# A change to a kernel

A Trainium2 kernel in raw Bass. Each change is traced through the code before it is run; then its result is given, and at the end why.

## The inputs

From the reference program:

~~~python
D_MODEL = 1024
BATCH = 1
SEQ = 512
DEPTH = 1
CHUNK = 64
SSD_HEADS = 8
SSD_HEAD_DIM = 64
SSD_WIDTH = SSD_HEADS * SSD_HEAD_DIM
SSD_GROUPS = 2
SSD_STATE = 128
CONV_WIDTH = 4
XBC_WIDTH = SSD_WIDTH + 2 * SSD_GROUPS * SSD_STATE
HGRN_HEADS = 4
HGRN_HEAD_DIM = 128
HGRN_WIDTH = HGRN_HEADS * HGRN_HEAD_DIM
HGRN_BLOCK = 32
MIX_WIDTH = SSD_WIDTH + HGRN_WIDTH
IN_WIDTH = SSD_WIDTH + XBC_WIDTH + SSD_HEADS + 4 * HGRN_WIDTH
N_EXPERT_GROUPS = 4
EXPERTS_PER_GROUP = 4
N_EXPERTS = N_EXPERT_GROUPS * EXPERTS_PER_GROUP
TOP_K = 2
EXPERT_DIM = 256
EPS = 1e-6
kernel_name = "hymba_ssd_hgrn2_hmoe_trunk"
_drawn_inputs = setup_inputs
def setup_inputs(seed: int = 0) -> dict:
    key = jax.random.key(seed)
    ks = jax.random.split(key, 24)
    f32 = jnp.float32
    nrm = lambda k, shp, sc: jax.random.normal(k, shp, f32) * sc
    dt0 = jnp.exp(jax.random.uniform(ks[5], (DEPTH, SSD_HEADS), f32, math.log(1e-3), math.log(1e-1)))
    return {
        "x": nrm(ks[0], (BATCH, SEQ, D_MODEL), 1.0),
        "norm_mix_w": 1.0 + nrm(ks[1], (DEPTH, D_MODEL), 0.02),
        "w_in": nrm(ks[2], (DEPTH, D_MODEL, IN_WIDTH), D_MODEL ** -0.5),
        "conv_w": nrm(ks[3], (DEPTH, CONV_WIDTH, XBC_WIDTH), CONV_WIDTH ** -0.5),
        "conv_b": nrm(ks[4], (DEPTH, XBC_WIDTH), 0.02),
        "dt_bias": dt0 + jnp.log(-jnp.expm1(-dt0)),
        "a_log": jnp.log(jax.random.uniform(ks[6], (DEPTH, SSD_HEADS), f32, 1.0, 16.0)),
        "d_skip": 1.0 + nrm(ks[7], (DEPTH, SSD_HEADS), 0.1),
        "ssd_norm_w": 1.0 + nrm(ks[8], (DEPTH, SSD_WIDTH), 0.02),
        "hgrn_lb_logits": nrm(ks[9], (DEPTH, HGRN_WIDTH), 0.1),
        "hgrn_norm_w": 1.0 + nrm(ks[10], (DEPTH, HGRN_WIDTH), 0.02),
        "w_out": nrm(ks[11], (DEPTH, MIX_WIDTH, D_MODEL), MIX_WIDTH ** -0.5),
        "norm_ffn_w": 1.0 + nrm(ks[12], (DEPTH, D_MODEL), 0.02),
        "router_group": nrm(ks[13], (DEPTH, D_MODEL, N_EXPERT_GROUPS), D_MODEL ** -0.5),
        "router_expert": nrm(ks[14], (DEPTH, D_MODEL, N_EXPERTS), D_MODEL ** -0.5),
        "w_gate": nrm(ks[15], (DEPTH, N_EXPERTS, D_MODEL, EXPERT_DIM), D_MODEL ** -0.5),
        "w_up": nrm(ks[16], (DEPTH, N_EXPERTS, D_MODEL, EXPERT_DIM), D_MODEL ** -0.5),
        "w_down": nrm(ks[17], (DEPTH, N_EXPERTS, EXPERT_DIM, D_MODEL), EXPERT_DIM ** -0.5),
        "final_norm_w": 1.0 + nrm(ks[18], (D_MODEL,), 0.02),
    }
def setup_inputs(seed=0):
    import zlib
    import numpy as np
    out = dict(_drawn_inputs(seed))
    spreads = {}
    factors = {'ssd_norm_w': 3.103, 'hgrn_norm_w': 3.097, 'norm_ffn_w': 2.897, 'final_norm_w': 2.906}
    for name, (base, spread) in spreads.items():
        noise = np.random.default_rng([zlib.crc32(name.encode()), seed]).standard_normal(out[name].shape)
        drawn = base * np.exp(spread * noise) if base else spread * noise
        out[name] = __import__('jax').numpy.asarray(drawn.astype(out[name].dtype))
    for name, factor in factors.items():
        out[name] = (out[name] * factor).astype(out[name].dtype)
    return out
~~~

## The kernel

This version passes the check below. Parts that the changes do not touch are left out, as marked.

~~~python
from contextlib import ExitStack
import concourse.bass as bass
from concourse import mybir
ALU = mybir.AluOpType
ACT = mybir.ActivationFunctionType
AX_X = mybir.AxisListType.X
F32 = mybir.dt.float32
F32R = mybir.dt.float32r
BF16 = mybir.dt.bfloat16
F16 = mybir.dt.float16
I32 = mybir.dt.int32
U32 = mybir.dt.uint32
P = 128
UNIT = 2048
EPS = 1e-6
BLK = 32
NEG = -1e30
NO_SLOT = 2048
LN_TERMS = (13, 11, 9, 7, 5, 3)
class Chain:
    def __init__(self, eng, sem):
        self.eng, self.sem, self.n = eng, sem, 0
    def mark(self, ins):
        self.n += 1
        ins.then_inc(self.sem, 1)
        return self.n
    def link(self, ins):
        self.mark(ins)
        self.eng.wait_ge(self.sem, self.n)
    def sync(self, n=None):
        self.eng.wait_ge(self.sem, self.n if n is None else n)
def trunk(nc, x, norm_mix_w, w_units, w_dt, conv_w, conv_b, dt_bias, a_log, d_skip, ssd_norm_w, hgrn_lb_logits,
          hgrn_norm_w, norm_ffn_w, w_cols, w_router, w_gate_up, w_down, final_norm_w, out):
    _, T, D = x.shape
    TT = T // P
    KD = D // P
    CONV = conv_w.shape[1]
    SH = dt_bias.shape[1]
    SW = ssd_norm_w.shape[1]
    XBC = conv_w.shape[2]
    SP = SW // SH
    HW = hgrn_norm_w.shape[1]
    HH = HW // P
    GS = 2
    HPG = SH // GS
    GW = SW // GS
    MT = (SW + HW) // P
    NE = w_gate_up.shape[0]
    G = w_router.shape[1] // KD - NE
    EG = NE // G
    FE = w_gate_up.shape[3] // KD
    assert T == 512 and D == 1024 and XBC == SW + 2 * GS * P and HPG * P == 512 and FE == 256
    UC = UNIT // KD
# ... lines 54 to 69 left out
    def evacuated(g):
        who = groups[g][1]
        return who, sum(w == who for _, w in groups[:g + 1])
# ... lines 73 to 83 left out
    U = unit_no
# ... lines 85 to 98 left out
    CONSTS = 6
    RAW = 3
    SPL = 2
    WSETS = 3
    HGB = 4
    HROW = D + 4
    NL = G + NE
    YB = 4
    with ExitStack() as ctx:
        def sb(name, shape, dt=F32):
            return ctx.enter_context(nc.sbuf_tensor(name, shape, dt))
        def sem(name):
            return ctx.enter_context(nc.semaphore(name))
        raw = sb("raw", [P, RAW, UNIT])
        wh = sb("wh", [P, SPL, UNIT], F32R)
        wl = sb("wl", [P, SPL, UNIT], F32R)
# ... lines 115 to 118 left out
        X = Xf[:, 0:TT * D].rearrange("p (t n) -> p t n", t=TT)
# ... lines 120 to 146 left out
        def part(n):
            a = ofs[0]
            ofs[0] += n
            return arena[:, a:a + n]
        W = HH * P
# ... lines 152 to 166 left out
        S = part(W)
# ... lines 168 to 171 left out
        E = arena[:, conv0:conv0 + SH * P]
# ... lines 173 to 178 left out
        raw_a = [raw[:, 0, :], raw[:, 1, :]]
        raw_b = [raw[:, 2, :], part(UNIT)]
        raw_c = [part(UNIT)]
# ... lines 182 to 186 left out
        hg = [Xf[:, j * HROW:(j + 1) * HROW] for j in range(HGB)]
        ysb = [part(D) for _ in range(YB)]
# ... lines 189 to 193 left out
        sil = part(FE)
        hid = part(FE)
# ... lines 196 to 211 left out
        before = part(P // 2).bitcast(BF16)
# ... lines 213 to 217 left out
        pairs = [arena[:, a:a + 2 * D].rearrange("p (c n) -> p c n", c=2) for a in (0, 2 * D, 8 * D, 10 * D)]
        assert ofs[0] <= 22528
        wch, wcl = acth[:, 0:UNIT], actl[:, 0:UNIT]
        gth = [acth[:, UNIT + b * D:UNIT + (b + 1) * D] for b in range(2)]
        gtl = [actl[:, UNIT + b * D:UNIT + (b + 1) * D] for b in range(2)]
        bank = [ctx.enter_context(nc.psum_tensor(f"bank{i}", [P, 512], F32)) for i in range(8)]
        x_in = [sem(f"x_in{i}") for i in range(TT)]
# ... lines 225 to 320 left out
        gl_ok = sem("gl_ok")
        wha_ok = sem("wha_ok")
        whb_ok = sem("whb_ok")
        whc_ok = sem("whc_ok")
        wla_ok = sem("wla_ok")
        wlb_ok = sem("wlb_ok")
        wlc_ok = sem("wlc_ok")
        gu_a = sem("gu_a")
        gu_b = sem("gu_b")
        sil_ok = sem("sil_ok")
        hid_ok = sem("hid_ok")
        hid_tr = sem("hid_tr")
        hh_ok = sem("hh_ok")
        hl_ok = sem("hl_ok")
        dn = sem("dn")
        y0_ok = sem("y0_ok")
        y1_ok = sem("y1_ok")
# ... lines 338 to 345 left out
        pair_in = [[sem(f"pair_in{t}_{c}") for c in range(2)] for t in range(TT)]
        h2_dram = nc.dram_tensor("h2_dram", (T, HROW), F32, kind="Internal").ap()
        pairs_dram = nc.dram_tensor("pairs_dram", (2 * T, D), F32, kind="Internal").ap()
        AHEAD_DVE = ((gl_ok, 2), (hl_ok, 1), (hid_ok, 1), (y1_ok, 1))
        CAP = 112
        MOST = (T + CAP - 1) // CAP
        IN_SET = [(NE - w + WSETS - 1) // WSETS for w in range(WSETS)]
        PER_Y = NE // YB
        def later_rounds(eng, body):
            eng.wait_ge(routed, 1)
            n = eng.value_load(rounds[0:1, 0:1], min_val=1, max_val=MOST)
            with eng.If(n > 1):
                with eng.Fori(1, n) as r:
                    body(r, r * NE)
            return n
        def set_uses(r, e):
            return r * IN_SET[e % WSETS] + e // WSETS + 1
        def y_free(eng, r, e, first_round):
            if e >= YB or not first_round:
                eng.wait_ge(sca_out[e % YB], (r * PER_Y + e // YB) * 16)
        def front_src(u):
            kind, c = units[u]
            return w_units[((co if kind == "o" else 0) + c) // UC]
        def split_by(eng, u):
            if u in pool_units:
                eng.wait_ge(wlp_ok, pool_units.index(u) + 1)
            else:
                eng.wait_ge(wl_ok, u + 1 - sum(n < u for n in pool_units))
        block = ctx.enter_context(nc.Block())
        @block.sync
        def _(sp):
# ... lines 377 to 408 left out
            def load_a(e):
                sp.dma_start(raw_a[e % WSETS], w_gate_up[e, 0]).then_inc(ra_in[e % WSETS], 16)
            def load_b(e):
                sp.dma_start(raw_b[e % WSETS], w_gate_up[e, 1]).then_inc(rb_in[e % WSETS], 16)
            def load_c(e):
                sp.dma_start(raw_c[e % WSETS], w_down[e]).then_inc(rc_in[e % WSETS], 16)
            def sp_round(r, base, first_round=False):
                for e in range(WSETS if first_round else 0, NE + 1):
                    held = base + e - WSETS + 1 if e >= WSETS else base
                    if e < NE:
                        sp.wait_ge(wla_ok, held * 2)
                        load_a(e)
                    if e - 1 >= (WSETS if first_round else 0):
                        before_c = base + e - WSETS if e > WSETS else base
                        sp.wait_ge(wlc_ok, before_c * 2)
                        load_c(e - 1)
                    if e < NE:
                        sp.wait_ge(wlb_ok, held * 2)
                        load_b(e)
            load_c(0)
# ... lines 429 to 454 left out
        def _(pool):
# ... lines 456 to 480 left out
            gp.memset(reset[:, 1, :].rearrange("p (n c) -> p n c", c=P)[:, :, 0:1], 0.0).then_inc(const_ok, 1)
            pool.wait_ge(dtw_h, 1)
            gp.tensor_tensor(dtwl[:, :], dtw[:, :], dtwh[:, :].bitcast(F32), ALU.subtract).then_inc(dtw_l, 1)
            def split_unit(u):
                pool.wait_ge(wh_ok, u + 1)
                gp.tensor_tensor(wl[:, u % SPL, :], raw[:, u % RAW, :], wh[:, u % SPL, :].bitcast(F32),
                                 ALU.subtract).then_inc(wlp_ok, 1)
            def weigh_gate(n, j):
                pool.wait_ge(ev_dve, evacuated(unit_end[U["g"][n]] - 2 + j)[1])
                c, t2 = slice(n * UC, (n + 1) * UC), slice(2 * j, 2 * j + 2)
                gp.tensor_tensor(sg[:, t2, c], sg[:, t2, c],
                                 bc[:, SW + n * UC:SW + (n + 1) * UC].unsqueeze(1).broadcast_to([P, 2, UC]),
                                 ALU.mult).then_inc(gw_ok, 1)
            for u in range(SPL):
                split_unit(u)
            pool.wait_ge(mixw_in, 32)
            weigh_gate(0, 0)
            weigh_gate(0, 1)
            weigh_gate(1, 0)
            split_unit(n_in + 1)
            weigh_gate(1, 1)
            pool.wait_ge(yg_ok, TT)
            gp.memset(onesb, 1.0)
            gp.memset(before, 1.0)
# ... lines 505 to 517 left out
            gp.affine_select(out=before, in_=before, compare_op=ALU.is_ge, fill=0.0, base=-1, pattern=[[1, P]],
                             channel_multiplier=-1).then_inc(moe_mem, 1)
            def gather(base, e, first_round):
                j = e % HGB
                if e >= HGB:
                    pool.wait_ge(hid_ok, base + e - HGB + 2)
                elif first_round:
                    pool.wait_ge(tab_ok, 1)
                else:
                    pool.wait_ge(hid_ok, base + 1)
                pool.sem_inc(pool_tick, 1)
                gp.indirect_dma_start(hg[j][0:CAP, :], None, h2_dram,
                                      bass.IndirectOffsetOnAxis(ap=gix[0:CAP, e:e + 1], axis=0),
                                      bounds_check=T - 1, oob_is_err=False).then_inc(gat_in[j], 16)
            def split_a(step, e):
                b = e % WSETS
                for h in range(2):
                    c = slice(h * UNIT // 2, (h + 1) * UNIT // 2)
                    pool.wait_ge(wha_ok, step * 2 + (h + 1))
                    gp.tensor_tensor(wl[:, 0, c], raw_a[b][:, c], wh[:, 0, c].bitcast(F32),
                                     ALU.subtract).then_inc(wla_ok, 1)
            def scatter(r, base, e):
                j = e % YB
                pool.wait_ge(y0_ok, base + e + 2)
                pool.wait_ge(y1_ok, base + e + 2)
                if e == 0:
                    pool.wait_ge(tab_ok, r * 2 + 2)
                pool.sem_inc(pool_tick, 1)
                gp.indirect_dma_start(pairs_dram, bass.IndirectOffsetOnAxis(ap=six[0:CAP, e:e + 1], axis=0),
                                      ysb[j][0:CAP, :], None, bounds_check=2 * T - 1, oob_is_err=False)\
                    .then_inc(sca_out[j], 16)
            def pool_round(r, base, first_round=False):
                if not first_round:
                    pool.wait_ge(tab_ok, r * 2 + 1)
                for e in range(HGB):
                    gather(base, e, first_round)
                if not first_round:
                    split_a(base, 0)
                split_a(base + 1, 1)
                for e in range(NE):
                    if e + 2 < NE:
                        split_a(base + e + 2, e + 2)
                    if e + HGB < NE:
                        gather(base, e + HGB, first_round)
                    scatter(r, base, e)
            split_a(0, 0)
            pool.wait_ge(h2_st, 16 * (n_front - n_in + 1))
            gp.memset(Xf[:, :].rearrange("p (j n) -> p j n", j=HGB)[:, :, D:HROW], 0.0).then_inc(zero_ok, 1)
            pool.wait_ge(zero_ok, 1)
            pool_round(0, 0, True)
            later_rounds(pool, pool_round)
        def conv_at(jj):
            return cvx[:, jj % 2, :] if jj < 4 else bct[:, jj - 4, :]
        def h4(ap):
            return ap.rearrange("p (m s c) -> p m s c", s=2, c=BLK)
        @block.scalar
        def _(act):
# ... lines 575 to 577 left out
            def round_unit(u):
                act.wait_ge(raw_in[u % RAW], 16 * (u // RAW + 1))
                if u >= SPL:
                    act.wait_ge(grp, unit_end[u - SPL])
                sc.activation(wh[:, u % SPL, :], raw[:, u % RAW, :], ACT.Copy).then_inc(wh_ok, 1)
            def root(dst, sums, scale, e=0):
                return sc.activation(dst, sums, ACT.Sqrt, scale=scale, bias=eps[:, e:e + 1])
            def round_turned(done, tt, banks=None):
                for i in (2 * tt, 2 * tt + 1):
                    act.wait_ge(tr_ok, done + i + 1)
                    half = i % 2
                    src = bank[i if banks is None else banks[half]]
                    dst = acth[:, :].rearrange("p (k t) -> p k t", k=KD)[:, 4 * half:4 * half + 4, tt * P:(tt + 1) * P]
                    sc.activation(dst, src[:, :].rearrange("p (k t) -> p k t", k=4), ACT.Copy).then_inc(ah_ok, 1)
            act.wait_ge(eps_ok, 1)
            root(hidh[:, 0:1], eps[:, 0:1], 1.0)
# ... lines 594 to 600 left out
            act.wait_ge(dtw_in, 16)
            sc.activation(dtwh[:, :], dtw[:, :], ACT.Copy).then_inc(dtw_h, 1)
            round_turned(0, TT - 2)
            round_turned(0, TT - 1)
# ... lines 605 to 608 left out
            for what, n in order:
# ... lines 610 to 695 left out
                elif what == "conv_t":
# ... lines 697 to 699 left out
                    dst = xs[:, :, j * P:(j + 1) * P] if j < 4 else btok[:, :, (j - 4) * P:(j - 3) * P]
                    sc.activation(dst, src, ACT.Copy).then_inc(cv_ev, 1)
                elif what == "ssd_scores":
                    act.wait_ge(ss_seg, n + 1)
# ... lines 704 to 724 left out
            def squares(s):
                u, tp = halves_out[s]
                act.wait_ge(ev_dve, evacuated(n_in_groups + s)[1])
                c = slice(units[u][1], units[u][1] + UC)
                for tt in (2 * tp, 2 * tp + 1):
                    n = (u - n_in) * TT + tt
                    last = sc.activation(sqs[:, n * UC:(n + 1) * UC], xres[:, tt, c], ACT.Square,
                                         accum_out=ss[:, tt, u - n_in:u - n_in + 1])
                return last
            def turned_high(s):
                for n in (2 * s, 2 * s + 1):
                    act.wait_ge(tk_ok, n + 1)
                    if n >= 2:
                        act.wait_ge(rk_ok, n - 1)
                    sc.activation(turnh[n % 2], bank[2 + n % 4][:, 0:UC], ACT.Copy).then_inc(tkh_ok, 1)
            def store_rows(u):
                act.wait_ge(h2_ok, unit_end[u] - n_in_groups)
                c = slice(units[u][1], units[u][1] + UC)
                act.dma_start(h2_dram[:, c].rearrange("(t p) n -> p t n", p=P), X[:, :, c]).then_inc(h2_st, 16)
            def halves(which):
                return [slice(h * UNIT // 2, (h + 1) * UNIT // 2) for h in which]
            def round_a(r, e):
                act.wait_ge(ra_in[e % WSETS], set_uses(r, e) * 16)
                for c in halves((0, 1)):
                    sc.activation(wh[:, 0, c], raw_a[e % WSETS][:, c], ACT.Copy).then_inc(wha_ok, 1)
            def round_b(r, e):
                act.wait_ge(rb_in[e % WSETS], set_uses(r, e) * 16)
                for c in halves((0, 1)):
                    sc.activation(wh[:, 1, c], raw_b[e % WSETS][:, c], ACT.Copy).then_inc(whb_ok, 1)
            def round_c(r, base, e):
                act.wait_ge(dn, (base + e) * 2 + 2)
                act.wait_ge(rc_in[e % WSETS], set_uses(r, e) * 16)
                for c in halves((0, 1)):
                    sc.activation(wch[:, c], raw_c[e % WSETS][:, c], ACT.Copy).then_inc(whc_ok, 1)
            act.wait_ge(rtw_ok, 1)
            sc.activation(rth[:, :, 0:NL], rtw, ACT.Copy).then_inc(rth_ok, 1)
            last_half = len(halves_out) - 1
            for s, (u, tp) in enumerate(halves_out):
# ... lines 763 to 785 left out
            ch.link(sc.activation(dec[:, 0, 0:1], ident[:, 0:1], ACT.Silu))
            def round_tokens(step, b):
                for h in range(2):
                    act.wait_ge(g_tr, step * 2 + (h + 1))
                    sc.activation(gth[b][:, h * 512:(h + 1) * 512], bank[2 + h][:, :], ACT.Copy).then_inc(gh_ok, 1)
            def act_expert(r, base, e, first_round):
                step, b = base + e, e % 2
                if e:
                    round_c(r, base, e)
                act.wait_ge(gu_b, step + 1)
                sc.activation(sil, bank[b][:, 0:FE], ACT.Silu,
                              scale=hg[e % HGB][:, D:D + 1]).then_inc(sil_ok, 1)
                if e == 0:
                    round_tokens(base + 1, 1)
                if e + 1 < NE:
                    round_b(r, e + 1)
                act.wait_ge(hid_tr, step + 1)
                sc.activation(hidh[:, :], bank[4][:, 0:FE], ACT.Copy).then_inc(hh_ok, 1)
                if e + 2 < NE:
                    act.wait_ge(gu_a, step + 2)
                    round_a(r, e + 2)
                    round_tokens(step + 2, b)
                act.wait_ge(dn, step * 2 + 3)
                y_free(act, r, e, first_round)
                sc.activation(ysb[e % YB][:, 0:512], bank[5][:, :], ACT.Copy).then_inc(y0_ok, 1)
            def act_round(r, base, first_round=False):
                if not first_round:
                    round_a(r, 0)
                    round_b(r, 0)
                    round_c(r, base, 0)
                round_tokens(base, 0)
                act.wait_ge(gu_a, base + 1)
                round_a(r, 1)
                for e in range(NE):
                    act_expert(r, base, e, first_round)
            act.sem_inc(y0_ok, 1)
            act_round(0, 0, True)
            later_rounds(act, act_round)
            ch.link(sc.activation(dec[:, 0, 0:1], ident[:, 0:1], ACT.Sqrt))
            for tt in range(TT):
# ... lines 826 to 829 left out
        def _(dve):
            ve = nc.vector
            ch = Chain(dve, dve_step)
            def rest_turned(done, tt, banks=None):
                for i in (2 * tt, 2 * tt + 1):
                    dve.wait_ge(ah_ok, done + i + 1)
                    half = i % 2
                    src = bank[i if banks is None else banks[half]]
                    ks = slice(4 * half, 4 * half + 4)
                    dst = actl[:, :].rearrange("p (k t) -> p k t", k=KD)[:, ks, tt * P:(tt + 1) * P]
                    hi = acth[:, :].rearrange("p (k t) -> p k t", k=KD)[:, ks, tt * P:(tt + 1) * P].bitcast(F32)
                    ve.tensor_tensor(dst, src[:, :].rearrange("p (k t) -> p k t", k=4), hi,
                                     ALU.subtract).then_inc(al_ok, 1)
            def split_unit(u):
                dve.wait_ge(wh_ok, u + 1)
                ve.tensor_tensor(wl[:, u % SPL, :], raw[:, u % RAW, :], wh[:, u % SPL, :].bitcast(F32),
                                 ALU.subtract).then_inc(wl_ok, 1)
            def hg_normed(tt):
                for hd in range(HH):
                    c = slice(SW + hd * P, SW + (hd + 1) * P)
                    ve.scalar_tensor_tensor(X[:, tt, c], X[:, tt, c], st[:, 1, tt * HH + hd:tt * HH + hd + 1],
                                            sg[:, tt, hd * P:(hd + 1) * P], ALU.mult, ALU.mult)
            def ssd_normed(tt):
                for gr in range(GS):
                    c = slice(gr * GW, (gr + 1) * GW)
                    ins = ve.scalar_tensor_tensor(X[:, tt, c], X[:, tt, c],
                                                  st[:, 1, 16 + tt * GS + gr:17 + tt * GS + gr],
                                                  bc[:, c], ALU.mult, ALU.mult)
                ins.then_inc(yg_ok, 1)
# ... lines 859 to 872 left out
            for what, n in order:
# ... lines 874 to 966 left out
                elif what == "hg_decays":
# ... lines 968 to 976 left out
                    NB = W // BLK
# ... lines 978 to 1094 left out
            def turned_low(s):
                for n in (2 * s, 2 * s + 1):
                    dve.wait_ge(tkh_ok, n + 1)
                    ve.tensor_tensor(turnl[n % 2], bank[2 + n % 4][:, 0:UC], turnh[n % 2].bitcast(F32),
                                     ALU.subtract).then_inc(tkl_ok, 1)
            def add_residual(s):
                u, tp = halves_out[s]
                c, t2 = slice(units[u][1], units[u][1] + UC), slice(2 * tp, 2 * tp + 2)
                dve.wait_ge(grp, n_in_groups + s + 1)
                ve.tensor_tensor(xres[:, t2, c], bank[s % 2][:, :].rearrange("p (t n) -> p t n", t=2),
                                 xres[:, t2, c], ALU.add).then_inc(ev_dve, 1)
            def weigh_rows(s):
                u, tp = halves_out[s]
                c, t2 = slice(units[u][1], units[u][1] + UC), slice(2 * tp, 2 * tp + 2)
                dve.wait_ge(ev_dve, evacuated(n_in_groups + s)[1])
                ve.tensor_tensor(X[:, t2, c], xres[:, t2, c],
                                 bc[:, c].unsqueeze(1).broadcast_to([P, 2, UC]), ALU.mult).then_inc(h2_ok, 1)
# ... lines 1112 to 1144 left out
            def first_max(scores, top, hot, eq, w, wm):
                ch.link(ve.tensor_reduce(top, scores, AX_X, ALU.max))
                ch.link(ve.tensor_tensor(eq, scores, top.unsqueeze(2).broadcast_to([P, TT, 4]), ALU.is_equal))
                ch.link(ve.tensor_tensor(w, eq, prio.unsqueeze(1).broadcast_to([P, TT, 4]), ALU.mult))
                ch.link(ve.tensor_reduce(wm, w, AX_X, ALU.max))
                ch.link(ve.tensor_tensor(hot, w, wm.unsqueeze(2).broadcast_to([P, TT, 4]), ALU.is_equal))
# ... lines 1151 to 1154 left out
            ve.tensor_tensor(r4[:, 0], lgg, r1[:, 0].unsqueeze(2).broadcast_to([P, TT, G]),
                             ALU.subtract).then_inc(ge_in, 1)
            pick = r16[:, 0].rearrange("p t (g j) -> p t g j", g=G)
            ch.link(ve.tensor_tensor(pick, lge, ghot.unsqueeze(3).broadcast_to([P, TT, G, EG]), ALU.mult))
# ... lines 1159 to 1161 left out
            first_max(rest, r1[:, 2], hot2, r4[:, 2], r4[:, 3], r1[:, 5])
            ve.tensor_tensor(r1[:, 3], r1[:, 2], r1[:, 1], ALU.subtract).then_inc(e2_in, 1)
            for n, hot in ((1, hot1), (2, hot2)):
                ins = ve.tensor_tensor(r16[:, n].rearrange("p t (g j) -> p t g j", g=G),
# ... lines 1166 to 1180 left out
            def find_all():
                for c in range(2):
                    ve.tensor_tensor(onehot[:, c], iota1.unsqueeze(1).broadcast_to([P, TT, P]),
                                     slot[:, c].unsqueeze(2).broadcast_to([P, TT, P]),
                                     ALU.is_equal).then_inc(tab_q, 1)
            def tables(r):
                dve.wait_ge(tab_mm, r + 1)
                ve.tensor_scalar(gix, bank[7][:, 0:NE], float(NO_SLOT), None, ALU.add).then_inc(tab_ok, 1)
                ve.tensor_scalar(six, bank[7][:, NE:2 * NE], float(NO_SLOT), None, ALU.add).then_inc(tab_ok, 1)
# ... lines 1190 to 1196 left out
            ve.tensor_copy(rounds, rnd[:, 1:2]).then_inc(routed, 1)
            def rest_tokens(step, b):
                for h in range(2):
                    c = slice(h * 512, (h + 1) * 512)
                    dve.wait_ge(gh_ok, step * 2 + (h + 1))
                    ve.tensor_tensor(gtl[b][:, c], bank[2 + h][:, :], gth[b][:, c].bitcast(F32),
                                     ALU.subtract).then_inc(gl_ok, 1)
            def split_b(step, e, h):
                c = slice(h * UNIT // 2, (h + 1) * UNIT // 2)
                dve.wait_ge(whb_ok, step * 2 + (h + 1))
                ve.tensor_tensor(wl[:, 1, c], raw_b[e % WSETS][:, c], wh[:, 1, c].bitcast(F32),
                                 ALU.subtract).then_inc(wlb_ok, 1)
            def split_c(step, e, h):
                c = slice(h * UNIT // 2, (h + 1) * UNIT // 2)
                dve.wait_ge(whc_ok, step * 2 + (h + 1))
                ve.tensor_tensor(wcl[:, c], raw_c[e % WSETS][:, c], wch[:, c].bitcast(F32),
                                 ALU.subtract).then_inc(wlc_ok, 1)
            def dve_expert(r, base, e, first_round):
                step, b = base + e, e % 2
                if e:
                    split_c(step, e, 0)
                    split_c(step, e, 1)
                dve.wait_ge(sil_ok, step + 1)
                ve.scalar_tensor_tensor(hid, bank[b][:, FE:2 * FE], hg[e % HGB][:, D:D + 1], sil, ALU.mult,
                                        ALU.mult).then_inc(hid_ok, 1)
                if e == 0:
                    rest_tokens(base + 1, 1)
                if e + 1 < NE:
                    split_b(step + 1, e + 1, 0)
                dve.wait_ge(hh_ok, step + 1)
                ve.tensor_tensor(hidl[:, :], bank[4][:, 0:FE], hidh[:, :].bitcast(F32), ALU.subtract).then_inc(hl_ok, 1)
                if e + 1 < NE:
                    split_b(step + 1, e + 1, 1)
                if e + 2 < NE:
                    rest_tokens(step + 2, b)
                dve.wait_ge(dn, step * 2 + 4)
                y_free(dve, r, e, first_round)
                ve.tensor_copy(ysb[e % YB][:, 512:1024], bank[6][:, :]).then_inc(y1_ok, 1)
            def dve_round(r, base, first_round=False):
                if not first_round:
                    for j in range(YB):
                        dve.wait_ge(sca_out[j], r * (16 * PER_Y))
                    ve.tensor_scalar(iota1, iota1, float(CAP), None, ALU.add).then_inc(next_ok, 1)
                    dve.wait_ge(next_ok, r)
                    find_all()
                    tables(r)
                split_b(base, 0, 0)
                split_b(base, 0, 1)
                split_c(base, 0, 0)
                split_c(base, 0, 1)
                rest_tokens(base, 0)
                for e in range(NE):
                    dve_expert(r, base, e, first_round)
            for freed, n in AHEAD_DVE:
                dve.sem_inc(freed, n)
# ... lines 1252 to 1261 left out
            def add_pairs(tt):
                for c in range(2):
                    dve.wait_ge(pair_in[tt][c], 16)
                    ins = ve.scalar_tensor_tensor(xres[:, tt, :], pairs[tt][:, c, :], r1[:, 8 + c, tt:tt + 1],
                                                  xres[:, tt, :], ALU.mult, ALU.add)
                    if c == 0:
                        ch.link(ins)
                ins.then_inc(res_ok, 1)
            def final_norm(tt):
                dve.wait_ge(fsd_ok, tt + 1)
                ch.link(ve.reciprocal(st[:, 1, tt:tt + 1], st[:, 5, tt:tt + 1]))
                ve.scalar_tensor_tensor(xres[:, tt, :], xres[:, tt, :], st[:, 1, tt:tt + 1], bc[:, :], ALU.mult,
                                        ALU.mult).then_inc(fin_ok, 1)
# ... lines 1275 to 1280 left out
        def _(pe):
# ... lines 1282 to 1284 left out
            def keep_warm(n):
                for _ in range(n):
                    te.matmul(bank[1][:, 0:P], ones[:, :], upto[:, :], start=True, stop=True)
# ... lines 1288 to 1296 left out
            def products(acc_ap, terms):
                n = len(terms)
                for j, (a, b) in enumerate(terms):
                    ins = te.matmul(acc_ap, a, b, start=(j == 0), stop=(j == n - 1))
                return ins
            def turn_mixed(tt):
                pe.wait_ge(yg_ok, tt + 1)
                for half in range(2):
                    for k in range(4):
                        ins = te.transpose(bank[turn_banks[tt][half]][:, k * P:(k + 1) * P],
                                           X[:, tt, (4 * half + k) * P:(4 * half + k + 1) * P], ident[:, :])
                    ins.then_inc(tr_ok, 1)
# ... lines 1309 to 1336 left out
            def constant_columns():
                pe.wait_ge(const_in, 16 * CONSTS)
                te.transpose(bank[2][:, 0:44], rows[0:44, :], ident[0:44, 0:44]).then_inc(cols_t, 1)
# ... lines 1340 to 1484 left out
            def turn_rows(s):
                u, tp = halves_out[s]
                pe.wait_ge(ev_dve, evacuated(n_in_groups + s)[1])
                for n in (2 * s, 2 * s + 1):
                    k = 2 * (u - n_in) + n % 2
                    if n >= 4:
                        pe.wait_ge(tkl_ok, n - 3)
                    for h in range(2):
                        ins = te.transpose(bank[2 + n % 4][:, h * P:(h + 1) * P],
                                           xres[:, 2 * tp + h, k * P:(k + 1) * P], ident[:, :])
                    ins.then_inc(tk_ok, 1)
            def route(s):
                u, tp = halves_out[s]
                for n in (2 * s, 2 * s + 1):
                    k = 2 * (u - n_in) + n % 2
                    pe.wait_ge(tkh_ok, n + 1)
                    te.matmul(bank[6 + tp][0:2 * NL, 0:UC], rth[:, k, :], turnh[n % 2], start=(k == 0), stop=False)
                    pe.wait_ge(tkl_ok, n + 1)
                    ins = te.matmul(bank[6 + tp][0:2 * NL, 0:UC], rth[:, k, :], turnl[n % 2], start=False,
                                    stop=(k == KD - 1))
                    ins.then_inc(rk_ok, 1)
# ... lines 1506 to 1537 left out
            def find_all(r):
                for c in range(2):
                    pe.wait_ge(tab_q, r * 2 + c + 1)
                    for tt in range(TT):
                        ins = te.matmul(bank[7][:, 0:2 * NE], onehot[:, c, tt, :],
                                        vals[:, c, tt].rearrange("p i e -> p (i e)"),
                                        start=(c == 0 and tt == 0), stop=(c == 1 and tt == TT - 1))
                ins.then_inc(tab_mm, 1)
            def turn_tokens(r, base, e):
                step, j = base + e, e % HGB
                pe.wait_ge(gat_in[j], (r * (NE // HGB) + e // HGB + 1) * 16)
                pe.wait_ge(gl_ok, step * 2 + 2)
                for half in range(2):
                    for k in range(4):
                        ins = te.transpose(bank[2 + half][:, k * P:(k + 1) * P],
                                           hg[j][:, (4 * half + k) * P:(4 * half + k + 1) * P], ident[:, :])
                    ins.then_inc(g_tr, 1)
            def gate_up(b, slot, ks, first, last):
                kh = KD // 2
                uh = wh[:, slot, :].rearrange("p (k n) -> p k n", k=kh)
                ul = wl[:, slot, :].rearrange("p (k n) -> p k n", k=kh)
                for k in ks:
                    kt = slot * kh + k
                    ah, al_ = gth[b][:, kt * P:(kt + 1) * P], gtl[b][:, kt * P:(kt + 1) * P]
                    te.matmul(bank[b][:, :], ah, uh[:, k, :], start=(first and k == 0), stop=False)
                    te.matmul(bank[b][:, :], ah, ul[:, k, :], start=False, stop=False)
                    ins = te.matmul(bank[b][:, :], al_, uh[:, k, :], start=False, stop=(last and k == kh - 1))
                return ins
            def gate_up_a(step, b):
                pe.wait_ge(gl_ok, step * 2 + 3)
                pe.wait_ge(hid_ok, step)
                pe.wait_ge(wla_ok, step * 2 + 1)
                gate_up(b, 0, (0, 1), True, False)
                pe.wait_ge(wla_ok, step * 2 + 2)
                gate_up(b, 0, (2, 3), False, False).then_inc(gu_a, 1)
            def pe_expert(r, base, e):
                step, b = base + e, e % 2
                pe.wait_ge(gl_ok, step * 2 + 4)
                pe.wait_ge(wlb_ok, step * 2 + 2)
                gate_up(b, 1, range(4), False, True).then_inc(gu_b, 1)
                if e == 0:
                    turn_tokens(r, base, 1)
                if e + 1 < NE:
                    gate_up_a(step + 1, 1 - b)
                pe.wait_ge(hid_ok, step + 2)
                pe.wait_ge(hl_ok, step + 1)
                for k in range(2):
                    ins = te.transpose(bank[4][:, k * P:(k + 1) * P], hid[:, k * P:(k + 1) * P], ident[:, :])
                ins.then_inc(hid_tr, 1)
                if e + 2 < NE:
                    turn_tokens(r, base, e + 2)
                pe.wait_ge(hl_ok, step + 2)
                pe.wait_ge(wlc_ok, step * 2 + 2)
                c3h = wch.rearrange("p (k n) -> p k n", k=2)
                c3l = wcl.rearrange("p (k n) -> p k n", k=2)
                for h in range(2):
                    pe.wait_ge(y0_ok if h == 0 else y1_ok, step + 1)
                    terms = []
                    for k in range(2):
                        c, n = slice(k * P, (k + 1) * P), slice(h * 512, (h + 1) * 512)
                        terms += [(hidh[:, c], c3h[:, k, n]), (hidh[:, c], c3l[:, k, n]), (hidl[:, c], c3h[:, k, n])]
                    products(bank[5 + h][:, :], terms).then_inc(dn, 1)
            def pe_round(r, base):
                find_all(r)
                keep_warm(14)
                turn_tokens(r, base, 0)
                keep_warm(4)
                gate_up_a(base, 0)
                for e in range(NE):
                    pe_expert(r, base, e)
            pe_round(0, 0)
            later_rounds(pe, pe_round)
_SENT = ["x", "norm_mix_w", "w_units", "w_dt", "conv_w", "conv_b", "dt_bias", "a_log", "d_skip", "ssd_norm_w",
         "hgrn_lb_logits", "hgrn_norm_w", "norm_ffn_w", "w_cols", "w_router", "w_gate_up", "w_down",
         "final_norm_w"]
def kernel(**inputs):
# ... lines 1614 to 1635 left out
    for name in _SENT:
        a = np.ascontiguousarray(sent[name])
        arrays[f"in_{name}_dram"] = a
        args.append(nc.dram_tensor(f"in_{name}_dram", a.shape, mybir.dt.from_np(a.dtype), kind="ExternalInput").ap())
    shape = np.shape(inputs["x"])
    args.append(nc.dram_tensor("out_0_dram", shape, F32, kind="ExternalOutput").ap())
# ... lines 1642 to 1645 left out
~~~

## The check

Each version is built for the chip and then run in the instruction-level simulator with its race detector on. The run must end, and the outputs must be finite and agree with the reference within bounds. A version can fail by a data race, a semaphore race, a deadlock, NaN or inf, wrong values, a read of memory that it has not written, or a refusal by the build. The simulator fills memory that was never written with NaN and refuses most reads of bytes that still belong to an earlier tile.

## Change 1, to the kernel above

~~~diff
--- before.py
+++ after.py
@@ -218,6 +218,10 @@
         pairs = [arena[:, a:a + 2 * D].rearrange("p (c n) -> p c n", c=2) for a in (0, 2 * D, 8 * D, 10 * D)]
         assert ofs[0] <= 22528
         wch, wcl = acth[:, 0:UNIT], actl[:, 0:UNIT]
+        def down_high(e):
+            return wh[:, 0, :] if e == NE - 1 else wch
+        def down_low(e):
+            return wl[:, 0, :] if e == NE - 1 else wcl
         gth = [acth[:, UNIT + b * D:UNIT + (b + 1) * D] for b in range(2)]
         gtl = [actl[:, UNIT + b * D:UNIT + (b + 1) * D] for b in range(2)]
         bank = [ctx.enter_context(nc.psum_tensor(f"bank{i}", [P, 512], F32)) for i in range(8)]
@@ -324,6 +328,7 @@
         whc_ok = sem("whc_ok")
         wla_ok = sem("wla_ok")
         wlb_ok = sem("wlb_ok")
+        wl1_ok = sem("wl1_ok")
         wlc_ok = sem("wlc_ok")
         gu_a = sem("gu_a")
         gu_b = sem("gu_b")
@@ -346,7 +351,7 @@
         pair_in = [[sem(f"pair_in{t}_{c}") for c in range(2)] for t in range(TT)]
         h2_dram = nc.dram_tensor("h2_dram", (T, HROW), F32, kind="Internal").ap()
         pairs_dram = nc.dram_tensor("pairs_dram", (2 * T, D), F32, kind="Internal").ap()
-        AHEAD_DVE = ((gl_ok, 2), (hl_ok, 1), (hid_ok, 1), (y1_ok, 1))
+        AHEAD_DVE = ((gl_ok, 2), (hl_ok, 1), (hid_ok, 1))
         CAP = 112
         MOST = (T + CAP - 1) // CAP
         IN_SET = [(NE - w + WSETS - 1) // WSETS for w in range(WSETS)]
@@ -363,6 +368,10 @@
         def y_free(eng, r, e, first_round):
             if e >= YB or not first_round:
                 eng.wait_ge(sca_out[e % YB], (r * PER_Y + e // YB) * 16)
+        def wait_a(eng, r, blocks, half=0):
+            eng.wait_ge(wla_ok, r * (2 * NE - 1) + 2 * blocks + half - (blocks >= 2))
+            if blocks >= 2:
+                eng.wait_ge(wl1_ok, r + 1)
         def front_src(u):
             kind, c = units[u]
             return w_units[((co if kind == "o" else 0) + c) // UC]
@@ -416,7 +425,7 @@
                 for e in range(WSETS if first_round else 0, NE + 1):
                     held = base + e - WSETS + 1 if e >= WSETS else base
                     if e < NE:
-                        sp.wait_ge(wla_ok, held * 2)
+                        wait_a(sp, r, max(e - WSETS + 1, 0))
                         load_a(e)
                     if e - 1 >= (WSETS if first_round else 0):
                         before_c = base + e - WSETS if e > WSETS else base
@@ -532,6 +541,8 @@
             def split_a(step, e):
                 b = e % WSETS
                 for h in range(2):
+                    if e == 1 and h == 1:
+                        continue
                     c = slice(h * UNIT // 2, (h + 1) * UNIT // 2)
                     pool.wait_ge(wha_ok, step * 2 + (h + 1))
                     gp.tensor_tensor(wl[:, 0, c], raw_a[b][:, c], wh[:, 0, c].bitcast(F32),
@@ -743,19 +754,22 @@
                 act.dma_start(h2_dram[:, c].rearrange("(t p) n -> p t n", p=P), X[:, :, c]).then_inc(h2_st, 16)
             def halves(which):
                 return [slice(h * UNIT // 2, (h + 1) * UNIT // 2) for h in which]
-            def round_a(r, e):
+            def round_a(r, e, which=(0, 1)):
                 act.wait_ge(ra_in[e % WSETS], set_uses(r, e) * 16)
-                for c in halves((0, 1)):
+                for c in halves(which):
                     sc.activation(wh[:, 0, c], raw_a[e % WSETS][:, c], ACT.Copy).then_inc(wha_ok, 1)
             def round_b(r, e):
                 act.wait_ge(rb_in[e % WSETS], set_uses(r, e) * 16)
                 for c in halves((0, 1)):
                     sc.activation(wh[:, 1, c], raw_b[e % WSETS][:, c], ACT.Copy).then_inc(whb_ok, 1)
             def round_c(r, base, e):
-                act.wait_ge(dn, (base + e) * 2 + 2)
+                if e == NE - 1:
+                    act.wait_ge(gu_a, base + NE)
+                else:
+                    act.wait_ge(dn, (base + e) * 2 + 2)
                 act.wait_ge(rc_in[e % WSETS], set_uses(r, e) * 16)
                 for c in halves((0, 1)):
-                    sc.activation(wch[:, c], raw_c[e % WSETS][:, c], ACT.Copy).then_inc(whc_ok, 1)
+                    sc.activation(down_high(e)[:, c], raw_c[e % WSETS][:, c], ACT.Copy).then_inc(whc_ok, 1)
             act.wait_ge(rtw_ok, 1)
             sc.activation(rth[:, :, 0:NL], rtw, ACT.Copy).then_inc(rth_ok, 1)
             last_half = len(halves_out) - 1
@@ -788,37 +802,49 @@
                 for h in range(2):
                     act.wait_ge(g_tr, step * 2 + (h + 1))
                     sc.activation(gth[b][:, h * 512:(h + 1) * 512], bank[2 + h][:, :], ACT.Copy).then_inc(gh_ok, 1)
+            def silu(step, e):
+                act.wait_ge(gu_b, step + 1)
+                sc.activation(sil, bank[e % 2][:, 0:FE], ACT.Silu,
+                              scale=hg[e % HGB][:, D:D + 1]).then_inc(sil_ok, 1)
             def act_expert(r, base, e, first_round):
                 step, b = base + e, e % 2
-                if e:
+                if 0 < e < NE - 1:
                     round_c(r, base, e)
-                act.wait_ge(gu_b, step + 1)
-                sc.activation(sil, bank[b][:, 0:FE], ACT.Silu,
-                              scale=hg[e % HGB][:, D:D + 1]).then_inc(sil_ok, 1)
-                if e == 0:
-                    round_tokens(base + 1, 1)
-                if e + 1 < NE:
-                    round_b(r, e + 1)
+                if e + 2 < NE:
+                    act.wait_ge(gu_a, step + 2)
+                    round_a(r, e + 2, (0,))
                 act.wait_ge(hid_tr, step + 1)
                 sc.activation(hidh[:, :], bank[4][:, 0:FE], ACT.Copy).then_inc(hh_ok, 1)
                 if e + 2 < NE:
-                    act.wait_ge(gu_a, step + 2)
-                    round_a(r, e + 2)
+                    round_a(r, e + 2, (1,))
                     round_tokens(step + 2, b)
+                if e + 1 < NE:
+                    silu(step + 1, e + 1)
+                if e + 2 < NE:
+                    round_b(r, e + 2)
+                elif e + 1 < NE:
+                    round_c(r, base, e + 1)
                 act.wait_ge(dn, step * 2 + 3)
                 y_free(act, r, e, first_round)
                 sc.activation(ysb[e % YB][:, 0:512], bank[5][:, :], ACT.Copy).then_inc(y0_ok, 1)
+                act.wait_ge(dn, step * 2 + 4)
+                sc.activation(ysb[e % YB][:, 512:1024], bank[6][:, :], ACT.Copy).then_inc(y1_ok, 1)
             def act_round(r, base, first_round=False):
                 if not first_round:
+                    act.wait_ge(dn, base * 2 + 2)
                     round_a(r, 0)
                     round_b(r, 0)
                     round_c(r, base, 0)
                 round_tokens(base, 0)
                 act.wait_ge(gu_a, base + 1)
                 round_a(r, 1)
+                round_tokens(base + 1, 1)
+                silu(base, 0)
+                round_b(r, 1)
                 for e in range(NE):
                     act_expert(r, base, e, first_round)
             act.sem_inc(y0_ok, 1)
+            act.sem_inc(y1_ok, 1)
             act_round(0, 0, True)
             later_rounds(act, act_round)
             ch.link(sc.activation(dec[:, 0, 0:1], ident[:, 0:1], ACT.Sqrt))
@@ -1209,29 +1235,30 @@
             def split_c(step, e, h):
                 c = slice(h * UNIT // 2, (h + 1) * UNIT // 2)
                 dve.wait_ge(whc_ok, step * 2 + (h + 1))
-                ve.tensor_tensor(wcl[:, c], raw_c[e % WSETS][:, c], wch[:, c].bitcast(F32),
+                ve.tensor_tensor(down_low(e)[:, c], raw_c[e % WSETS][:, c], down_high(e)[:, c].bitcast(F32),
                                  ALU.subtract).then_inc(wlc_ok, 1)
+            def hidden(step, e):
+                dve.wait_ge(sil_ok, step + 1)
+                ve.scalar_tensor_tensor(hid, bank[e % 2][:, FE:2 * FE], hg[e % HGB][:, D:D + 1], sil, ALU.mult,
+                                        ALU.mult).then_inc(hid_ok, 1)
             def dve_expert(r, base, e, first_round):
                 step, b = base + e, e % 2
-                if e:
+                if 0 < e < NE - 1:
                     split_c(step, e, 0)
                     split_c(step, e, 1)
-                dve.wait_ge(sil_ok, step + 1)
-                ve.scalar_tensor_tensor(hid, bank[b][:, FE:2 * FE], hg[e % HGB][:, D:D + 1], sil, ALU.mult,
-                                        ALU.mult).then_inc(hid_ok, 1)
-                if e == 0:
-                    rest_tokens(base + 1, 1)
-                if e + 1 < NE:
-                    split_b(step + 1, e + 1, 0)
                 dve.wait_ge(hh_ok, step + 1)
                 ve.tensor_tensor(hidl[:, :], bank[4][:, 0:FE], hidh[:, :].bitcast(F32), ALU.subtract).then_inc(hl_ok, 1)
-                if e + 1 < NE:
-                    split_b(step + 1, e + 1, 1)
                 if e + 2 < NE:
                     rest_tokens(step + 2, b)
-                dve.wait_ge(dn, step * 2 + 4)
-                y_free(dve, r, e, first_round)
-                ve.tensor_copy(ysb[e % YB][:, 512:1024], bank[6][:, :]).then_inc(y1_ok, 1)
+                if e + 1 < NE:
+                    hidden(step + 1, e + 1)
+                if e + 2 < NE:
+                    split_b(step + 2, e + 2, 0)
+                elif e + 1 < NE:
+                    split_c(step + 1, e + 1, 0)
+                    split_c(step + 1, e + 1, 1)
+                if e + 2 < NE:
+                    split_b(step + 2, e + 2, 1)
             def dve_round(r, base, first_round=False):
                 if not first_round:
                     for j in range(YB):
@@ -1245,6 +1272,13 @@
                 split_c(base, 0, 0)
                 split_c(base, 0, 1)
                 rest_tokens(base, 0)
+                c = slice(UNIT // 2, UNIT)
+                dve.wait_ge(wha_ok, (base + 1) * 2 + 2)
+                ve.tensor_tensor(wl[:, 0, c], raw_a[1][:, c], wh[:, 0, c].bitcast(F32), ALU.subtract).then_inc(wl1_ok, 1)
+                rest_tokens(base + 1, 1)
+                hidden(base, 0)
+                split_b(base + 1, 1, 0)
+                split_b(base + 1, 1, 1)
                 for e in range(NE):
                     dve_expert(r, base, e, first_round)
             for freed, n in AHEAD_DVE:
@@ -1563,22 +1597,24 @@
                     te.matmul(bank[b][:, :], ah, ul[:, k, :], start=False, stop=False)
                     ins = te.matmul(bank[b][:, :], al_, uh[:, k, :], start=False, stop=(last and k == kh - 1))
                 return ins
-            def gate_up_a(step, b):
+            def gate_up_a(r, step, e, b):
                 pe.wait_ge(gl_ok, step * 2 + 3)
                 pe.wait_ge(hid_ok, step)
-                pe.wait_ge(wla_ok, step * 2 + 1)
+                wait_a(pe, r, e, 1)
                 gate_up(b, 0, (0, 1), True, False)
-                pe.wait_ge(wla_ok, step * 2 + 2)
+                if e == 1:
+                    pe.wait_ge(wl1_ok, r + 1)
+                else:
+                    wait_a(pe, r, e + 1)
                 gate_up(b, 0, (2, 3), False, False).then_inc(gu_a, 1)
-            def pe_expert(r, base, e):
-                step, b = base + e, e % 2
+            def gate_up_b(step, b):
                 pe.wait_ge(gl_ok, step * 2 + 4)
                 pe.wait_ge(wlb_ok, step * 2 + 2)
                 gate_up(b, 1, range(4), False, True).then_inc(gu_b, 1)
-                if e == 0:
-                    turn_tokens(r, base, 1)
+            def pe_expert(r, base, e):
+                step, b = base + e, e % 2
                 if e + 1 < NE:
-                    gate_up_a(step + 1, 1 - b)
+                    gate_up_a(r, step + 1, e + 1, 1 - b)
                 pe.wait_ge(hid_ok, step + 2)
                 pe.wait_ge(hl_ok, step + 1)
                 for k in range(2):
@@ -1586,10 +1622,12 @@
                 ins.then_inc(hid_tr, 1)
                 if e + 2 < NE:
                     turn_tokens(r, base, e + 2)
+                if e + 1 < NE:
+                    gate_up_b(step + 1, 1 - b)
                 pe.wait_ge(hl_ok, step + 2)
                 pe.wait_ge(wlc_ok, step * 2 + 2)
-                c3h = wch.rearrange("p (k n) -> p k n", k=2)
-                c3l = wcl.rearrange("p (k n) -> p k n", k=2)
+                c3h = down_high(e).rearrange("p (k n) -> p k n", k=2)
+                c3l = down_low(e).rearrange("p (k n) -> p k n", k=2)
                 for h in range(2):
                     pe.wait_ge(y0_ok if h == 0 else y1_ok, step + 1)
                     terms = []
@@ -1602,7 +1640,9 @@
                 keep_warm(14)
                 turn_tokens(r, base, 0)
                 keep_warm(4)
-                gate_up_a(base, 0)
+                gate_up_a(r, base, 0, 0)
+                turn_tokens(r, base, 1)
+                gate_up_b(base, 0)
                 for e in range(NE):
                     pe_expert(r, base, e)
             pe_round(0, 0)
~~~

### Trace

1. Hunks in diff order.
 - `down_high`/`down_low`: expert NE-1 = 15 uses `wh[:, 0, :]` and `wl[:, 0, :]` instead of `wch`/`wcl`.
 - New semaphore `wl1_ok`. `y1_ok` leaves `AHEAD_DVE`.
 - `wait_a` is added, and `load_a` in SP uses it.
 - `split_a` on Pool skips expert 1, half 1.
 - ACT: `round_a` by halves; a new wait in `round_c` for e = 15; `silu` split out; `act_expert` reordered; ACT also copies bank 6 and increments `y1_ok`; a `dn` wait opens later rounds.
 - DVE: `hidden` split out, order changed, expert 1's half of `wl[:, 0]` written here, bank 6 copy removed.
 - PE: `gate_up_b` split out and moved, `turn_tokens(1)` moved, `wait_a` used.

2. Does `wait_a` count right? Pool posts 2 per expert but 1 for expert 1, so 31 per round. After experts 0, 1, 2 and 3 the count is 2, 3, 5 and 7. The formula for blocks 1, 2, 3, 4 gives 2, 3, 5, 7. The half form gives e=0: 1, e=1: 3, e=2: 4+1-1 = 4, e=15: 30+1-1 = 30. All match, and round r adds r*31. `wl1_ok` is posted once per round, and `r + 1` matches. Each of the two semaphores has one incrementing engine, so a count cannot be met by another engine's post. Subtraction from a loop expression already occurs in `held = base + e - WSETS + 1`.

3. SP loads. `load_a(3)` waits blocks 1: expert 0 has been read out of `raw_a[0]`. `load_a(4)` waits 3 and `wl1_ok` 1: Pool's half and DVE's half of `raw_a[1]` are both done, and ACT's rounding precedes them through `wha_ok`. `load_a(15)` waits blocks 13 = 25, which is experts 0 to 12. In round 1, `load_a(0..2)` wait 31, and set 1's last user, expert 13, is inside that count.

4. Expert 1's second half on DVE: `ve.tensor_tensor(wl[:, 0, c], raw_a[1][:, c], ...)`. It waits `wha_ok` at base*2+4. ACT posts that in `round_a(r, 1)`, after `gu_a >= base+1`, so PE has finished expert 0's `wl[:, 0]`. PE waits `wl1_ok` before k = 2, 3. Pool's expert 2 overwrite waits `wha_ok` 5 and 6, which follow ACT's `gu_a >= 2`, which follows PE's reads. Ordered both ways.

5. `round_a(e+2, (0,))` now comes before the `hid_tr` wait. Does it overwrite a `wh[:, 0]` still in use? `gu_a >= step+2` means expert e+1's half A is finished on PE, and PE waited on the splits that read `wh`. The `(1,)` call follows in ACT's FIFO queue; `wha_ok` still gets two posts in order.

6. PE's first trips: `gate_up_a(0)` bank 0, `turn_tokens(1)` with `gl_ok >= 4` (2 ahead plus tokens 0), `gate_up_b(0)`. Expert 0: `gate_up_a(1)` wants `gl_ok` 5, `hid_ok` 1 (the ahead one), `wla_ok` 3, `wl1_ok` 1; then `hid_ok` 2, transposes, `turn_tokens(2)` with `gl_ok` 6, `gate_up_b(1)` with `wlb_ok` 4, then the down product.
 ACT: `round_tokens(0)`, `gu_a` 1, `round_a(1)`, `round_tokens(1)`, `silu(0)`, `round_b(1)`; then `gu_a` 2, half of `round_a(2)`, `hid_tr` 1, hidh, the other half, `round_tokens(2)`, `silu(1)`, `round_b(2)`, `dn` 3, `dn` 4.
 DVE: splits of 0, `rest_tokens(0)`, the `wl1` half, `rest_tokens(1)`, `hidden(0)`, `split_b(1)`; then hidl, `rest_tokens(2)`, `hidden(1)`, `split_b(2)`.
 Each wait points to something earlier in another queue; no cycle.

7. Middle trip, e = 5. PE's `gate_up_a(6)` needs Pool's `split_a(6)`, issued in Pool's iteration 4 before `scatter(4)`; its `wha_ok` comes from ACT's expert 4. `gate_up_b(6)` needs `split_b(6)`, from DVE's expert 4. The down product needs `split_c(5)`, first in DVE's expert 5, fed by `round_c(5)`, which waits `dn` 12, the end of expert 4. ACT's `round_b(7)` needs `load_b(7)`: SP ahead of it waits `wlc_ok` 8 (through expert 3) and `wlb_ok` 10 (through expert 4). Both are already done. Pool's `gather(9)` waits `hid_ok` 7, hidden 5 done. No hang.

8. Buffers that lived under the removed DVE `dn` wait. `hidl(step+1)` waits `hh_ok`, hence `hid_tr`, whose transposes follow the previous down product on PE; the Trainium skill's page on TensorE says matmuls complete in program order. The same chain guards `hidh`. `hid` is rewritten by `hidden(e+1)` after `hh_ok` for e, so its transposes are done. `sil` is rewritten by `silu(e+1)` after `gu_b`, which PE posts after `hid_ok >= step+2`. `gth[b]`/`gtl[b]` for e+2 follow `hid_tr`, after expert e's half B. `wh[:, 1]` for e+2 follows `gu_b` of e+1.

9. PSUM. Bank 1-b is read by ACT, then by DVE after `sil_ok`; PE's next write there waits `hid_ok`. The Trainium skill's PSUM page makes even two readers of one bank collide; banks 2 and 3 are serialised by `gh_ok`, bank 4 by `hh_ok`. Bank 6 is now read by ACT after `dn` step*2+4, and PE rewrites it after `y1_ok >= step+1`. The ahead post moved to `act.sem_inc(y1_ok, 1)`, so the count holds. `y_free` on ACT covers both halves of `ysb`.

10. Last expert. In expert 14, ACT runs `silu(15)`, then `round_c(15)` after `gu_a >= base+16`, which is expert 15's half A complete. So `wh[:, 0]` is free of PE and Pool readers, and `wl[:, 0]` likewise before `split_c(15)`. `whc_ok` and `wlc_ok` keep expert order. PE reads at `wlc_ok` base*2+32. `wch` of expert 14 is untouched meanwhile. ACT expert 15 does only hidh and the two copies; DVE only hidl. F32R output and k=2 views match `wch`.

11. A later round overwrites `wh[:, 0]` in `round_a(r, 0)`: `act.wait_ge(dn, base * 2 + 2)`. ACT's own copy wait, `dn` step*2+4 at step = base-1, gives the same number for the last down product, so it is done. Pool's `wl[:, 0]` write follows through `wha_ok`. DVE's tables wait on all `sca_out`.

12. Left-out parts: ACT's roundings of expert 0 before the first round, the initial `dn` posts and the tail's `pairs` loads are not printed. The verdict does not lean on them.

13. Weighing: no fault was found in counts, buffer reuse, banks or queue order. The riskiest new access is the last expert's down weights in `wh[:, 0, :]`, closed by `act.wait_ge(gu_a, base + NE)` and, for the next round, by the `dn` wait. A pass is forecast; the remaining risk lies in unprinted waits.

Verdict before the run: it passes the check (chance of passing: 88 in 100).

### Result

The version passed the check.

## Why change 1 passed

A near version failed with a semaphore race:

~~~text
SemaphoreRace: PE (I-6042) waits for semaphore $206 wla_ok >= 3, which can be met by Pool (I-493) (incremented it to 3) and also by Pool (I-495) (incremented it to 4): on hardware the wait may pass after either.
~~~

From that version to this one (the hunks that bear on the fault; 4 others are left out):

~~~diff
--- before.py
+++ after.py
@@ -369,4 +369,8 @@
             if e >= YB or not first_round:
                 eng.wait_ge(sca_out[e % YB], (r * PER_Y + e // YB) * 16)
+        def wait_a(eng, r, blocks, half=0):
+            eng.wait_ge(wla_ok, r * (2 * NE - 1) + 2 * blocks + half - (blocks >= 2))
+            if blocks >= 2:
+                eng.wait_ge(wl1_ok, r + 1)
         def front_src(u):
             kind, c = units[u]
@@ -535,10 +539,8 @@
                                       bass.IndirectOffsetOnAxis(ap=gix[0:CAP, e:e + 1], axis=0),
                                       bounds_check=T - 1, oob_is_err=False).then_inc(gat_in[j], 16)
-            def split_a(r, step, e):
+            def split_a(step, e):
                 b = e % WSETS
                 for h in range(2):
                     if e == 1 and h == 1:
-                        pool.wait_ge(wl1_ok, r + 1)
-                        pool.sem_inc(wla_ok, 1)
                         continue
                     c = slice(h * UNIT // 2, (h + 1) * UNIT // 2)
@@ -1596,10 +1598,13 @@
                     ins = te.matmul(bank[b][:, :], al_, uh[:, k, :], start=False, stop=(last and k == kh - 1))
                 return ins
-            def gate_up_a(step, b):
+            def gate_up_a(r, step, e, b):
                 pe.wait_ge(gl_ok, step * 2 + 3)
                 pe.wait_ge(hid_ok, step)
-                pe.wait_ge(wla_ok, step * 2 + 1)
+                wait_a(pe, r, e, 1)
                 gate_up(b, 0, (0, 1), True, False)
-                pe.wait_ge(wla_ok, step * 2 + 2)
+                if e == 1:
+                    pe.wait_ge(wl1_ok, r + 1)
+                else:
+                    wait_a(pe, r, e + 1)
                 gate_up(b, 0, (2, 3), False, False).then_inc(gu_a, 1)
             def gate_up_b(step, b):
~~~

The weak point is expert 1. DVE now writes the second half of `wl[:, 0]`, so Pool posts only one `wla_ok` for that expert. The version holds because every `wla_ok` increment hangs on a `gp.tensor_tensor` in `split_a`. DVE's half has its own `wl1_ok`, and `wait_a` subtracts the missing post with `- (blocks >= 2)`.

The near version kept two posts per expert: after `pool.wait_ge(wl1_ok, r + 1)` it ran `pool.sem_inc(wla_ok, 1)`. PE's `pe.wait_ge(wla_ok, step * 2 + 1)` at step 1 is the `wla_ok >= 3` of the message. Expert 0 makes posts 1 and 2, so by the counts 3 and 4 in the message I-493 is expert 1's half 0 `tensor_tensor` and I-495 is that `sem_inc`.

The rule comes from the message and a skill page. By the Trainium skill's PSUM page, a sequencer instruction waits only for earlier work to be dispatched, not completed. The `wl1_ok` wait does not close this, since DVE's half, as printed for this version, waits for `wha_ok` 4, not for Pool's half 0. So the bare increment could reach 3 while half 0 was unfinished, and PE could read it early (not run on a chip).

Now PE waits 3 for half 0 and `pe.wait_ge(wl1_ok, r + 1)` for half 1.

The trace in hindsight. The forecast was right. Step 12 claims too much. Recounted: 31 posts per round; 2, 3, 5, 7 after experts 0 to 3; 25 for `load_a(15)`; `dn` 12 for `round_c(5)`; `wlc_ok` base*2+32.

Step 2 decided the counts, but its reason is too weak: "one incrementing engine" also described `wla_ok` in the near version, where both posts were Pool's. What matters here is that each post rides on a compute instruction, which the trace never checked. The step 13 choice, `wh[:, 0, :]`, is sound but is not where the near version broke.

Step 12 lists left-out lines (the first roundings, the initial `dn` posts and the `pairs` loads) and says that the verdict does not lean on them. It does: PE posts `dn` twice per expert, so step 7's `dn` 12 is the end of expert 4 only with two posts ahead of expert 0. The pass settles these lines for the simulator only.

To carry over. When a change moves one of a semaphore's posts to another engine, check that every post that a wait does not count rides on a later compute instruction of the one engine that makes the counted posts, or is ordered after the wait or after the posts that the wait counts. A bare `sem_inc` on the same queue is not by itself ordered behind that queue's unfinished work, even if it keeps the count uniform.
